# A change to a kernel

A Trainium2 kernel in raw Bass. Each change is traced through the code before it is run; then its result is given, and at the end why.

## The inputs

From the reference program:

~~~python
D_MODEL = 1024
BATCH = 1
SEQ = 256
DEPTH = 2
GRID_W = 64
CTX_LEN = 256
CHUNK = 128
Q_BLOCK = 128
RET_HEADS = 4
RET_DK = 32
RET_DV = 64
GLA_HEADS = 4
GLA_DK = 32
GLA_DV = 64
GLA_LOWRANK = 16
GLA_TAU = 16.0
DIFF_HEADS = 4
DIFF_DH = 64
ROPE_BASE = 10000.0
D_MIX = RET_HEADS * RET_DV + GLA_HEADS * GLA_DV + 2 * DIFF_HEADS * DIFF_DH
IN_WIDTHS = (RET_HEADS * RET_DK, RET_HEADS * RET_DK, RET_HEADS * RET_DV, RET_HEADS * RET_DV,
             GLA_HEADS * GLA_DK, GLA_HEADS * GLA_DK, GLA_HEADS * GLA_DV, GLA_HEADS * GLA_DV, GLA_LOWRANK,
             2 * DIFF_HEADS * DIFF_DH, 2 * DIFF_HEADS * DIFF_DH, 2 * DIFF_HEADS * DIFF_DH)
N_IN = 3088
N_EXPERTS = 64
TOP_K = 6
N_GROUPS = 8
TOPK_GROUPS = 4
D_EXPERT = 256
D_SHARED = 256
ROUTED_SCALE = 2.5
MOE_BLOCK = 128
EPS = 1e-6
kernel_name = 'hybrid_ret_gla_diffattn_moe_dit_block'
_drawn_inputs = setup_inputs
def setup_inputs(seed: int = 0) -> dict:
    key = jax.random.key(seed)
    ks = jax.random.split(key, 32)
    f32 = jnp.float32
    L, D = DEPTH, D_MODEL
    nrm = lambda k, shape, s: jax.random.normal(k, shape, f32) * s
    gamma = 1.0 - 2.0 ** (-5.0 - jnp.arange(RET_HEADS, dtype=f32))
    ret_logit0 = jnp.log(gamma) - jnp.log1p(-gamma)
    return {
        'x': nrm(ks[0], (BATCH, SEQ, D), 1.0),
        'c': nrm(ks[1], (BATCH, D), 1.0),
        'ctx': nrm(ks[2], (BATCH, CTX_LEN, D), 1.0),
        'c_ctx': nrm(ks[3], (D,), 1.0),
        'w_mod': nrm(ks[4], (L, D, 6 * D), 0.5 * D ** -0.5),
        'b_mod': nrm(ks[5], (L, 6 * D), 0.01),
        'g_pre_mix': 1.0 + nrm(ks[6], (L, D), 0.05),
        'g_post_mix': 1.0 + nrm(ks[7], (L, D), 0.05),
        'g_pre_ffn': 1.0 + nrm(ks[8], (L, D), 0.05),
        'g_post_ffn': 1.0 + nrm(ks[9], (L, D), 0.05),
        'w_in': nrm(ks[10], (L, D, N_IN), D ** -0.5),
        'w_out': nrm(ks[11], (L, D_MIX, D), D_MIX ** -0.5),
        'ret_decay_logit': ret_logit0[None, None, :] + nrm(ks[12], (L, 2, RET_HEADS), 0.1),
        'gla_w_gate': nrm(ks[13], (L, 2, GLA_LOWRANK, GLA_HEADS * GLA_DK), GLA_LOWRANK ** -0.5),
        'gla_b_gate': nrm(ks[14], (L, 2, GLA_HEADS * GLA_DK), 0.1),
        'gla_norm_g': 1.0 + nrm(ks[15], (L, GLA_DV), 0.05),
        'diff_lambda': nrm(ks[16], (L, 4, DIFF_DH), 0.1),
        'diff_norm_g': 1.0 + nrm(ks[17], (L, 2 * DIFF_DH), 0.05),
        'w_router': nrm(ks[18], (L, D, N_EXPERTS), D ** -0.5),
        'router_bias': nrm(ks[19], (L, N_EXPERTS), 0.01),
        'w_exp_gate': nrm(ks[20], (L, N_EXPERTS, D, D_EXPERT), D ** -0.5),
        'w_exp_up': nrm(ks[21], (L, N_EXPERTS, D, D_EXPERT), D ** -0.5),
        'w_exp_down': nrm(ks[22], (L, N_EXPERTS, D_EXPERT, D), D_EXPERT ** -0.5),
        'w_sh_gate': nrm(ks[23], (L, D, D_SHARED), D ** -0.5),
        'w_sh_up': nrm(ks[24], (L, D, D_SHARED), D ** -0.5),
        'w_sh_down': nrm(ks[25], (L, D_SHARED, D), D_SHARED ** -0.5),
    }
def setup_inputs(seed=0):
    import zlib
    import numpy as np
    out = dict(_drawn_inputs(seed))
    spreads = {}
    factors = {}
    for name, (base, spread) in spreads.items():
        noise = np.random.default_rng([zlib.crc32(name.encode()), seed]).standard_normal(out[name].shape)
        drawn = base * np.exp(spread * noise) if base else spread * noise
        out[name] = __import__('jax').numpy.asarray(drawn.astype(out[name].dtype))
    for name, factor in factors.items():
        out[name] = (out[name] * factor).astype(out[name].dtype)
    return out
~~~

## The kernel

This version passes the check below. Parts that the changes do not touch are left out, as marked.

~~~python
import math
from contextlib import ExitStack
import numpy as np
import concourse.bass as bass
from concourse import mybir
D = 1024
P = 128
KO = D // P
DEPTH = 2
SEQ = 256
CTX = 256
TOK = SEQ + CTX
TILES = TOK // P
GRID_W = 64
N_IN = 3088
NE = 64
TOPK = 6
# ... lines 18 to 21 left out
SLOTS = 64
SLOTW = 3 * KO * DE
NSLOT = 4
# ... lines 25 to 27 left out
GLA_SCALE = 32 ** -0.5
DIFF_SCALE = 64 ** -0.5
TAU = 16.0
# ... lines 31 to 36 stand in the diff
    n = tokens * TOPK // SLOTS
    return (n + NSLOT - 1) // NSLOT * NSLOT
def shape_constants():
# ... lines 40 to 43 left out
    def rope(dh):
        quarter, half = dh // 4, dh // 2
        dd = i % dh
        which, w = dd // half, dd % half
# ... lines 48 to 52 left out
        first = w < quarter
# ... lines 54 to 80 left out
    c["zero"] = np.zeros((P, 96), f)
    q = np.arange(SEQ)[None, None, :]
    k = (np.arange(2)[None, :, None] * P + i[:, None, None])
# ... lines 84 to 90 stand in the diff
for _k, _v in CONSTS.items():
    COFF[_k] = (_at, _v.shape[1])
    _at += _v.shape[1]
CWIDTH = _at
def hybrid_block(nc, x, c, ctx, c_ctx, w_mod, b_mod, g_pre_mix, g_post_mix, g_pre_ffn, g_post_ffn,
# ... lines 96 to 98 left out
    f32, u32, i32 = mybir.dt.float32, mybir.dt.uint32, mybir.dt.int32
    ALU, ACT, AX = mybir.AluOpType, mybir.ActivationFunctionType, mybir.AxisListType
    stack = ExitStack()
    sems = {}
    def sem(name):
        if name not in sems:
            sems[name] = stack.enter_context(nc.semaphore(name))
# ... lines 106 to 111 stand in the diff
        wreg = sb("wreg", 2 * SLOTW)
        qkreg = sb("qkreg", SLOTW)
        vreg = sb("vreg", SLOTW)
        areg = sb("areg", SLOTW)
        tmp = sb("tmp", 4096)
# ... lines 117 to 125 left out
        lamt = sb("lamt", DEPTH * 8)
# ... lines 127 to 129 left out
        mskt = sb("mskt", len(LEVELS) * P, mybir.dt.uint8)
        retc = sb("retc", DEPTH * 5 * 4)
        st = sb("st", 512)
# ... lines 133 to 142 stand in the diff
        ngt = sb("ngt", 1, i32, parts=1)
        eps = sb("eps", 1)
        bank = [stack.enter_context(nc.psum_tensor(f"bank{i}", [P, 512], f32)) for i in range(8)]
        def const(name, parts=P):
# ... lines 147 to 154 stand in the diff
        mixT = areg[:, 0:TILES * D].rearrange("p (k t) -> p k t", k=KO)
        slot = [wreg[:, 0:SLOTW], wreg[:, SLOTW:2 * SLOTW], qkreg[:, :], vreg[:, :]]
        qk = qkreg[:, :].rearrange("p (n t) -> p n t", t=TOK)
# ... lines 158 to 177 left out
        full = [sem(f"bank{i}_full") for i in range(8)]
        free = [sem(f"bank{i}_free") for i in range(8)]
        uses, where, turn = [0] * 8, {}, {"g": 0, "l": 0}
        pools = {"g": (0, 1, 2, 3, 4, 5), "l": (6, 7)}
        def bank_of(pe, key, pool="g"):
# ... lines 183 to 189 left out
        def done(ins, key):
            ins.then_inc(full[where[key][0]], 1)
        def product(eng, key):
            b, n = where[key]
            eng.wait_ge(full[b], n + 1)
            return bank[b]
        def release(ins, key):
            ins.then_inc(free[where[key][0]], 1)
        def taken(eng, key):
            b, n = where[key]
            eng.wait_ge(free[b], n + 1)
        def ge(eng, s, v):
            if not (isinstance(v, int) and v <= 0):
                eng.wait_ge(s, v)
        class Chain:
            def __init__(self, eng, name):
                self.eng, self.s, self.n = eng, sem(name), 0
            def __call__(self, ins):
                self.n += 1
                ins.then_inc(self.s, 1)
                self.eng.wait_ge(self.s, self.n)
            def mark(self, ins):
                self.n += 1
                ins.then_inc(self.s, 1)
            def wait(self):
                if self.n:
                    self.eng.wait_ge(self.s, self.n)
        BOOT_LOADS = 28
        def boot(eng):
            eng.wait_ge(sem("boot_loaded"), 16 * BOOT_LOADS)
        def last_use(l, i):
# ... lines 221 to 233 stand in the diff
            else:
                eng.wait_ge(sem(f"x_done{l - 1}"), t + 1)
        @block.tensor
        def _(pe):
            mm, tr = nc.tensor.matmul, nc.tensor.transpose
            boot(pe)
            pe.wait_ge(sem("cond_done"), 1)
            for l in range(DEPTH):
# ... lines 242 to 244 left out
                def loaded(i, n=1):
                    loads[i % 2] += 16 * n
                    pe.wait_ge(sem(f"w{l}_{i % 2}_loaded"), loads[i % 2])
# ... lines 248 to 250 left out
                for k in range(KO):
                    w = loaded(k).rearrange("p (j n k) -> p j n k", j=6, k=KO)
                    for j in range(6):
                        for o in range(KO):
                            at = (j * KO + o) * 2
# ... lines 256 to 457 left out
                def broadcast(j, s, key):
                    for half in range(2):
                        b = bank_of(pe, key + (half,))
                        for i in range(4):
                            last = mm(b[:, i * P:(i + 1) * P], mcol[:, j, half * 4 + i, s:s + 1].to_broadcast([P, P]),
                                      ident, start=True, stop=True)
# ... lines 464 to 509 left out
                done(last, ("rank", l))
                b = bank_of(pe, ("cnt", l))
                for t in range(nt):
# ... lines 513 to 519 stand in the diff
                done(mm(b[:, 0:NE], xcol.to_broadcast([NE, P]), const("exc_b", NE)[:, 0:NE], start=True, stop=True), ("xs", l))
                b = bank_of(pe, ("xe", l))
# ... lines 522 to 528 left out
                pe.wait_ge(sem(f"shared_h{l}"), 2)
                for t in range(nt):
                    for half in range(2):
                        b = bank_of(pe, ("sd", l, t, half))
                        for m in range(2):
                            last = mm(b[:, :], areg[:, 4096 + m * 512 + t * P:4096 + m * 512 + (t + 1) * P],
# ... lines 535 to 601 stand in the diff
        def _(sp):
            n = [0]
            def load(dst, src):
                n[0] += 1
                sp.dma_start(dst, src).then_inc(sem("boot_loaded"), 16)
# ... lines 607 to 626 left out
            for l in range(DEPTH):
# ... lines 628 to 642 left out
                for k in range(KO):
                    slot_free(k)
                    sp.dma_start(slot[k % 2], w_mod[l].rearrange("(p k) n -> p k n", k=KO)[:, k, :])\
                        .then_inc(sem(f"w{l}_{k % 2}_loaded"), 16)
                for i, (col, width) in enumerate(IN_LOADS):
                    slot_free(KO + i)
                    s = (KO + i) % 2
                    sp.dma_start(slot[s][:, 0:KO * width].rearrange("p (k n) -> p k n", k=KO),
                                 w_in[l].rearrange("(p k) n -> p k n", k=KO)[:, :, col:col + width])\
                        .then_inc(sem(f"w{l}_{s}_loaded"), 16)
                for half in range(2):
                    slot_free(13 + half)
                    s = (13 + half) % 2
                    sp.dma_start(slot[s][:, 0:4096].rearrange("p (k n) -> p k n", k=KO),
                                 w_out[l].rearrange("(p k) n -> p k n", k=KO)[:, :, half * 512:(half + 1) * 512])\
                        .then_inc(sem(f"w{l}_{s}_loaded"), 16)
                slot_free(15)
                for dst, src in ((slot[1][:, 0:2048], w_sh_gate[l].rearrange("(p k) n -> p (k n)", k=KO)),
                                 (slot[1][:, 2048:4096], w_sh_up[l].rearrange("(p k) n -> p (k n)", k=KO)),
                                 (slot[1][:, 4096:6144], w_sh_down[l].rearrange("(p m) n -> p (m n)", m=2))):
                    sp.dma_start(dst, src).then_inc(sem(f"w{l}_1_loaded"), 16)
                def expert(e, j):
# ... lines 665 to 671 stand in the diff
                sp.wait_ge(sem(f"h2_{l}"), nt)
                expert(2, 2)
# ... lines 674 to 677 left out
                with sp.Fori(1, HAND) as g:
                    for j in range(NSLOT):
                        sp.wait_ge(sem(f"down{l}"), (g - 1) * NSLOT + j + 1)
                        expert(g * NSLOT + j, j)
                sp.wait_ge(sem(f"routed{l}"), 1)
                ng = sp.value_load(ngt[0:1, 0:1], min_val=0, max_val=extra_blocks(nt * P) // NSLOT) + NE // NSLOT
                with sp.Fori(HAND, ng) as g:
                    for j in range(NSLOT):
                        e = sp.value_load(tab[0:1, bass.ds(g * NSLOT + j, 1)], min_val=0, max_val=NE - 1)
# ... lines 687 to 695 stand in the diff
            sp.wait_ge(sem("stored"), 32)
        @block.scalar
        def _(act):
            A = nc.scalar.activation
# ... lines 700 to 706 left out
            A(lamt[:, 4:8], lamt[:, 0:4], ACT.Exp).then_inc(sem("boot_exps"), 1)
            act.wait_ge(sem("boot_ready"), 1)
            for l in range(DEPTH):
                nt = nt_of(l)
                ntok = nt * P
                nx = extra_blocks(ntok)
                def copy(out_, in_, key, scale=1.0, func=ACT.Copy):
                    release(A(out_, in_, func, scale=scale), key)
                def root_mean_square(src, junk, s, name):
                    chain(A(junk, src, ACT.Square, accum_out=st[:, s:s + 1]))
                    A(st[:, s + 1:s + 2], st[:, s:s + 1], ACT.Sqrt, scale=1.0 / D, bias=eps[:, 0:1])\
                        .then_inc(sem(name), 1)
# ... lines 719 to 726 left out
                for t in range(TILES):
                    s = 0 if t < 2 else 1
                    for half in range(2):
                        key = ("t1", l, t, half)
                        b = product(act, key)
                        for i in range(4):
                            k = half * 4 + i
                            last = A(hT[:, k, t * P:(t + 1) * P], b[:, i * P:(i + 1) * P], ACT.Identity,
                                     scale=mcol[:, SC1, k, s:s + 1], bias=mcol[:, SH1, k, s:s + 1])
# ... lines 736 to 856 left out
                copy(rsc[:, 0:nt * NE], product(act, ("rt", l))[:, 0:nt * NE], ("rt", l), func=ACT.Sigmoid)
                for m in range(2):
# ... lines 859 to 902 stand in the diff
            TT, TS, STT = V.tensor_tensor, V.tensor_scalar, V.scalar_tensor_tensor
            link = Chain(dve, "dve_chain")
# ... lines 905 to 911 stand in the diff
            TS(small[:, 16:32], retl[:, :], 0.0, None, ALU.min)
            lp = tmp[:, 0:512].rearrange("p (n two a) -> p n two a", two=2, a=64)
            prod4 = tmp[:, 512:768].rearrange("p (n a) -> p n a", a=64)
            link(TT(prod4, lp[:, :, 0, :], lp[:, :, 1, :], ALU.mult))
            total(lamt[:, 0:4], prod4).then_inc(sem("boot_sums"), 1)
# ... lines 917 to 921 left out
            for l in range(DEPTH):
                TT(lamt[:, 8 + l:9 + l], e4[:, l, 1:2], e4[:, l, 0:1], ALU.subtract)
                TS(diffg[:, l * 128:(l + 1) * 128], diffg[:, l * 128:(l + 1) * 128], 1.0 - lam_init(l), None, ALU.mult)
                link(TT(r5[:, l, 0:2, :], zmin[:, l], lnz[:, l], ALU.subtract))
                TS(lamt[:, 8 + l:9 + l], lamt[:, 8 + l:9 + l], -lam_init(l), None, ALU.add)
# ... lines 927 to 939 stand in the diff
                    if t >= 2:
                        product(dve, ("t1", l, t - 2, 1))
# ... lines 942 to 956 left out
                for i, n in enumerate((RQ, RK, 4, 5, 6, 7, 8, 9, 10, 11)):
# ... lines 958 to 964 left out
                    TT(qk[:, n, 0:SEQ], qk[:, n, 0:SEQ], part, ALU.add).then_inc(sem(f"roped{l}"), 1)
                for t in range(TILES):
                    key = ("z", l, t)
                    dve.wait_ge(sem(f"lnz{l}"), t + 1)
# ... lines 969 to 974 stand in the diff
                    release(STT(attd[:, h, 0:nt, :], b[:, 0:ntok].rearrange("p (t a) -> p t a", t=nt), 2.0,
                                ident.unsqueeze(1).to_broadcast([P, nt, P]), ALU.mult, ALU.mult), key)
# ... lines 977 to 1022 left out
                for h in range(4):
# ... lines 1024 to 1033 left out
                    for kt in range(TILES):
                        key = ("rs", l, h, kt)
                        b = product(dve, key)
                        if kt < 2:
                            ins = TT(ratt(h, kt), b[:, 0:SEQ], D4[:, kt, 1, :], ALU.mult)
                        else:
                            at = 1024 + (kt - 2) * 512
# ... lines 1041 to 1107 left out
                row = const("row")
# ... lines 1109 to 1146 left out
                n6 = nt * TOPK
# ... lines 1148 to 1155 left out
                w6, rk, xs, q6, lo = (small[:, 512 + 24 * i:512 + 24 * i + n6] for i in range(5))
# ... lines 1157 to 1161 left out
                for m in range(2):
                    taken(dve, ("sh", l, m, 0))
                    key = ("sh", l, m, 1)
                    b = product(dve, key)
                    ins = TT(areg[:, 4096 + m * 512:4096 + m * 512 + ntok], areg[:, 5120 + m * 512:5120 + m * 512 + ntok],
# ... lines 1167 to 1173 stand in the diff
                link(total(rk, PR3))
                b = product(dve, ("cnt", l))
                release(V.tensor_copy(small[0:NE, 1:2], b[0:NE, 0:1]), ("cnt", l))
# ... lines 1177 to 1187 left out
                TS(small[0:NE, 128:128 + nx], row[0:NE, 0:nx], small[0:NE, 2:3], None, ALU.is_ge).then_inc(sem(f"ended{l}"), 1)
                b = product(dve, ("nx", l))
                release(V.tensor_copy(small[0:1, 3:4], b[0:1, 0:1]), ("nx", l))
# ... lines 1191 to 1202 left out
                    link(STT(q6, rk, float(SLOTS * j), q6, ALU.is_ge, ALU.add))
                STT(lo, q6, -float(SLOTS), rk, ALU.mult, ALU.add)
                link(TT(xs, xs, q6, ALU.add))
# ... lines 1206 to 1261 stand in the diff
                for t in range(nt):
                    s = 0 if t < 2 else 1
                    dve.wait_ge(sem(f"rms4_{l}"), t + 1)
                    link(V.reciprocal(st[:, 40 + t:41 + t], st[:, 25 + 2 * t:26 + 2 * t]))
                    f = areg[:, t * D:(t + 1) * D]
                    link(STT(f, f, st[:, 40 + t:41 + t], qkreg[:, s * D:(s + 1) * D], ALU.mult, ALU.mult))
                    TT(Xt[:, t, :], Xt[:, t, :], f, ALU.add).then_inc(sem(f"x_done{l}"), 1)
        @block.gpsimd
# ... lines 1270 to 1280 stand in the diff
                for t in range(nt):
                    pool.wait_ge(sem(f"h2_{l}"), t + 1)
                    pool.dma_start(h2d[l][t * P:(t + 1) * P, :], tmp[:, (t % 2) * D:(t % 2 + 1) * D])\
                        .then_inc(sem(f"h2_stored{l}"), 16)
                    pool.wait_ge(sem(f"h2_stored{l}"), 16 * (t + 1))
                pool.wait_ge(sem(f"routed{l}"), 1)
# ... lines 1287 to 1323 stand in the diff
def kernel(**inputs):
    import concourse.bacc as bacc
    from concourse.bass_utils import run_bass_kernel_spmd
# ... lines 1327 to 1336 left out
~~~

## The check

Each version is built for the chip and then run in the instruction-level simulator with its race detector on. The run must end, and the outputs must be finite and agree with the reference within bounds. A version can fail by a data race, a semaphore race, a deadlock, NaN or inf, wrong values, a read of memory that it has not written, or a refusal by the build. The simulator fills memory that was never written with NaN and refuses most reads of bytes that still belong to an earlier tile. The race detector takes semaphore waits and drains, with what follows from them, as order. Queue order serves between TensorE's matmuls and transposes, except in the row-tile case below; on another engine it does not order a compute instruction's write after an earlier compute instruction's read, whatever the distance. It also counts as data races, when nothing orders them, two engines on one PSUM bank and 32-partition quadrant, reads included; two matmuls from different row tiles of one tiling mode into one bank and quadrant; and two Pool instructions in which different Q7 cores both read or both write the same 16 partitions, the cores being counted from each operand's start partition. A wait on an engine's compute instruction covers its earlier compute instructions. Most reads of SBUF or PSUM bytes last written under another tensor's name are refused, padding included.

## Change 1, to the kernel above

~~~diff
--- before.py
+++ after.py
@@ -31,6 +31,7 @@
 ROUTED_SCALE = 2.5
 IN_LOADS = ((0, 768), (768, 768), (1536, 528), (2064, 512), (2576, 512))
 BIG = 1e30
+ROUND = 2.0 ** 23
 def lam_init(layer):
     return 0.8 - 0.6 * math.exp(-0.3 * layer)
 def extra_blocks(tokens):
@@ -84,7 +85,6 @@
     c["dist"] = (q - k).reshape(P, 2 * SEQ).astype(f)
     c["row"] = np.broadcast_to(np.arange(P, dtype=f), (P, P))
     c["tok1"] = (np.arange(TILES)[None, :] * P + i[:, None] + 1).astype(f)
-    c["pad"] = np.stack([i + SEQ * (2 - l) + 1 for l in range(DEPTH)], 1).astype(f)
     return c, np.concatenate(masks, 1).astype(f)
 CONSTS, MASKS = shape_constants()
 COFF, _at = {}, 0
@@ -106,6 +106,8 @@
         return sems[name]
     def sb(name, width, dt=f32, parts=P):
         return stack.enter_context(nc.sbuf_tensor(name, [parts, width], dt))
+    def nt_of(l):
+        return TILES if l < DEPTH - 1 else 2
     with stack:
         X = sb("X", TILES * D)
         hreg = sb("hreg", TILES * D)
@@ -133,10 +135,9 @@
         glrT = areg[0:LOWRANK + 1, 6144 - TOK:6144]
         rsc = hreg[:, 3072:4096]
         small = tmp[:, 3448:4096]
-        idx = sb("idx", NE + extra_blocks(TOK) + NSLOT, u32)
-        wsl = sb("wsl", NE + extra_blocks(TOK) + NSLOT)
-        idxb = sb("idxb", NSLOT, u32)
-        wb = sb("wb", NSLOT)
+        idx = sb("idx", (NE + extra_blocks(TOK) + NSLOT) // 2, u32)
+        idxb = sb("idxb", 2, u32)
+        back = sb("back", TILES * TOPK, u32)
         ei8 = sb("ei8", TILES * 8, u32)
         gi8 = sb("gi8", TILES * 8, u32)
         tab = sb("tab", NE + extra_blocks(TOK), i32, parts=1)
@@ -147,8 +148,15 @@
             at, w = COFF[name]
             return cst[0:parts, at:at + w]
         ident = const("ident")
-        h2d = [nc.dram_tensor(f"h2_rows{l}", (SEQ * (2 - l) + SLOTS, D), f32).ap() for l in range(DEPTH)]
-        accd = [nc.dram_tensor(f"acc_rows{l}", (SEQ * (2 - l) + SLOTS, D), f32).ap() for l in range(DEPTH)]
+        h2d = [nc.dram_tensor(f"h2_rows{l}", (nt_of(l) * P, D), f32).ap() for l in range(DEPTH)]
+        yd = [nc.dram_tensor(f"expert_rows{l}", ((NE + extra_blocks(nt_of(l) * P)) * SLOTS, D), f32).ap()
+              for l in range(DEPTH)]
+        xgb = [hreg[:, i * D:(i + 1) * D] for i in range(2)]
+        xTb = [hreg[:, (2 + i) * D:(3 + i) * D] for i in range(2)]
+        yb = [tmp[:, i * 512:(i + 1) * 512] for i in range(NSLOT)]
+        silub, hidb, hidTb = ([tmp[:, at + i * P:at + (i + 1) * P] for i in range(2)] for at in (2048, 2304, 2560))
+        NBACK = 8
+        backb = [(vreg[:, i * D:(i + 1) * D] if i < 6 else qkreg[:, (i - 4) * D:(i - 3) * D]) for i in range(NBACK)]
         Xt = X[:, :].rearrange("p (t d) -> p t d", t=TILES)
         hT = hreg[:, :].rearrange("p (k t) -> p k t", k=KO)
         mix = hreg[:, :].rearrange("p (t d) -> p t d", t=TILES)
@@ -221,13 +229,8 @@
             return {8: ("v", l, 0, 3), 9: ("v", l, 1, 3), 10: ("qk", l, DQ + 3), 11: ("qk", l, DK + 3),
                     12: ("v", l, 2, 3), 13: ("m", l, 0, nt_of(l) - 1)}[i]
         block = stack.enter_context(nc.Block())
-        def nt_of(l):
-            return TILES if l < DEPTH - 1 else 2
         def streams(l):
             return (0, 1) if l < DEPTH - 1 else (0,)
-        def shared_stored(eng, l):
-            for par in range(2):
-                eng.wait_ge(sem(f"sh_stored{l}_{par}"), 16 * nt_of(l) // 2)
         def x_ready(eng, l, t):
             if l == 0:
                 boot(eng)
@@ -513,7 +516,7 @@
                     last = mm(b[0:NE, 0:1], msk[:, t * NE:(t + 1) * NE], const("ones")[:, 0:1], start=(t == 0), stop=(t == nt - 1))
                 done(last, ("cnt", l))
                 nx = extra_blocks(ntok)
-                nbt = NE + nx + NSLOT
+                npr = (NE + nx + NSLOT) // 2
                 xcol = small[0:NE, 0:1]
                 pe.wait_ge(sem(f"xcol{l}"), 1)
                 b = bank_of(pe, ("xs", l))
@@ -535,67 +538,73 @@
                                       wd[:, m, half * 512:(half + 1) * 512], start=(m == 0), stop=(m == 1))
                         done(last, ("sd", l, t, half))
                 b = bank_of(pe, ("slot", l), "l")
-                Lh = hreg[:, 1536:3072].rearrange("p (n s) -> p n s", s=SLOTS)
-                for t in range(nt):
-                    pe.wait_ge(sem(f"onehots{l}"), t + 1)
-                    Hh = tmp[:, 2048:2048 + TOPK * 2 * nbt].rearrange("p (k a) -> p k a", k=TOPK)
-                    for k in range(TOPK):
-                        last = mm(b[0:SLOTS, 0:2 * nbt], Lh[:, t * TOPK + k, :], Hh[:, k, :],
-                                  start=(t == 0 and k == 0), stop=(t == nt - 1 and k == TOPK - 1))
-                    if t < nt - 1:
-                        last.then_inc(sem(f"slots_used{l}"), 1)
-                    else:
-                        done(last, ("slot", l))
+                Lh = hreg[:, 0:nt * TOPK * P].rearrange("p (n s) -> p n s", s=P)
+                Hh = tmp[:, 2048:2048 + nt * TOPK * npr].rearrange("p (n a) -> p n a", a=npr)
+                pe.wait_ge(sem(f"onehots{l}"), 1)
+                for i in range(nt * TOPK):
+                    last = mm(b[:, 0:npr], Lh[:, i, :], Hh[:, i, :], start=(i == 0), stop=(i == nt * TOPK - 1))
+                done(last, ("slot", l))
                 for i in range(8):
                     pe.wait_ge(free[i], uses[i])
                 pe.wait_ge(sem(f"routed{l}"), 1)
                 ng = pe.value_load(ngt[0:1, 0:1], min_val=0, max_val=nx // NSLOT) + NE // NSLOT
-                def tokens_T(b, par):
-                    ge(pe, sem(f"gathered{l}_{par}"), (b + 2 - par) * 8)
-                    ge(pe, sem(f"xT_copied{l}"), b - 1)
-                    xg = hreg[0:SLOTS, par * D:(par + 1) * D].rearrange("p (n k) -> p n k", k=KO)
-                    mm(bank[par][:, 0:SLOTS], xg[:, :, 0], ident[0:SLOTS, 0:SLOTS], start=True, stop=True)
+                def tokens_T(q, par):
+                    ge(pe, sem(f"gathered{l}_{par}"), (q + 2 - par) * 8)
+                    ge(pe, sem(f"xT0_copied{l}"), q)
+                    ge(pe, sem(f"xT1_copied{l}"), q)
+                    xg = xgb[par].rearrange("p (n k) -> p n k", k=KO)
+                    mm(bank[0][:, 0:P], xg[:, :, 0], ident, start=True, stop=True)
                     for k in range(1, KO):
-                        last = tr(bank[par][:, k * SLOTS:(k + 1) * SLOTS], xg[:, :, k], ident[0:SLOTS, 0:SLOTS])
+                        last = tr(bank[k // 4][:, k % 4 * P:(k % 4 + 1) * P], xg[:, :, k], ident)
                     last.then_inc(sem(f"xT{l}"), 1)
-                def gate_up(b, g, j):
-                    pe.wait_ge(sem(f"we{l}_{j}_loaded"), (g + 1) * 48)
-                    ge(pe, sem(f"xT_copied{l}"), b + 1)
-                    ge(pe, sem(f"hidden{l}"), b - 1)
-                    w = slot[j][:, 0:4096].rearrange("p (w k n m) -> p w k n m", w=2, k=KO, m=2)
-                    xT = hreg[:, 2048 + (j % 2) * 512:2560 + (j % 2) * 512].rearrange("p (k s) -> p k s", k=KO)
-                    for a in range(2):
+                def gate_up(b, j, ks):
+                    w = slot[j][:, 0:4096].rearrange("p (a k n) -> p a k n", a=2, k=KO)
+                    xT = xTb[j // 2].rearrange("p (k s) -> p k s", k=KO)[:, :, j % 2 * SLOTS:(j % 2 + 1) * SLOTS]
+                    for k in ks:
                         for m in range(2):
-                            for k in range(KO):
-                                last = mm(bank[2 + j % 2][:, (a * 2 + m) * SLOTS:(a * 2 + m + 1) * SLOTS],
-                                          w[:, a, k, :, m], xT[:, k, :], start=(k == 0), stop=(k == KO - 1))
-                    last.then_inc(sem(f"gate_up{l}"), 1)
+                            last = mm(bank[2 + j % 2][m * SLOTS:(m + 1) * SLOTS, 0:2 * P].rearrange("p (a n) -> p a n", a=2),
+                                      xT[:, k, :], w[:, :, k, m * P:(m + 1) * P], start=(k == 0), stop=(k == KO - 1))
+                    return last
+                def hidden_T(b, j):
+                    ge(pe, sem(f"hidden{l}"), b + 1)
+                    ge(pe, sem(f"hidT_copied{l}"), b - 1)
+                    mm(bank[4 + j % 2][:, 0:P], hidb[j % 2], ident, start=True, stop=True).then_inc(sem(f"hidT{l}"), 1)
                 def down(b, j):
-                    ge(pe, sem(f"hidden{l}"), b + 1)
-                    ge(pe, sem(f"y0_out{l}"), b - 1)
-                    ge(pe, sem(f"y1_out{l}"), b - 1)
+                    ge(pe, sem(f"hidT_copied{l}"), b + 1)
+                    ge(pe, sem(f"y_out{l}"), b - 1)
                     w = slot[j][:, 4096:6144].rearrange("p (m n) -> p m n", m=2)
-                    hid = hreg[:, 3072 + (j % 2) * 128:3200 + (j % 2) * 128]
-                    for half in range(2):
-                        for m in range(2):
-                            last = mm(bank[4 + 2 * (j % 2) + half][0:SLOTS, :], hid[:, m * SLOTS:(m + 1) * SLOTS],
+                    for m in range(2):
+                        for half in range(2):
+                            last = mm(bank[6 + j % 2][half * SLOTS:(half + 1) * SLOTS, :], hidTb[j % 2][:, m * SLOTS:(m + 1) * SLOTS],
                                       w[:, m, half * 512:(half + 1) * 512], start=(m == 0), stop=(m == 1))
                     last.then_inc(sem(f"down{l}"), 1)
                 def group(g):
                     for j in range(NSLOT):
                         b = g * NSLOT + j
-                        tokens_T(b + 1, (j + 1) % 2)
-                        gate_up(b, g, j)
-                        if not (isinstance(b, int) and b == 0):
+                        first = isinstance(b, int) and b == 0
+                        if j % 2:
+                            tokens_T(g * 2 + (j + 1) // 2, (j + 1) // 2 % 2)
+                        pe.wait_ge(sem(f"we{l}_{j}_loaded"), (g + 1) * 48)
+                        if j % 2 == 0:
+                            ge(pe, sem(f"xT0_copied{l}"), g * 2 + j // 2 + 1)
+                            ge(pe, sem(f"xT1_copied{l}"), g * 2 + j // 2 + 1)
+                        ge(pe, sem(f"hidden{l}"), b - 1)
+                        gate_up(b, j, range(KO // 2))
+                        if not first:
+                            hidden_T(b - 1, (j - 1) % NSLOT)
+                        gate_up(b, j, range(KO // 2, KO)).then_inc(sem(f"gate_up{l}"), 1)
+                        if not first:
                             down(b - 1, (j - 1) % NSLOT)
                 tokens_T(0, 0)
                 group(0)
                 with pe.Fori(1, ng) as g:
                     group(g)
+                hidden_T(ng * NSLOT - 1, NSLOT - 1)
                 down(ng * NSLOT - 1, NSLOT - 1)
-                pe.wait_ge(sem(f"y0_out{l}"), ng * NSLOT)
-                pe.wait_ge(sem(f"y1_out{l}"), ng * NSLOT)
-                pe.wait_ge(sem(f"xT_copied{l}"), ng * NSLOT + 1)
+                pe.wait_ge(sem(f"y_out{l}"), ng * NSLOT)
+                pe.wait_ge(sem(f"hidT_copied{l}"), ng * NSLOT)
+                pe.wait_ge(sem(f"xT0_copied{l}"), ng * 2 + 1)
+                pe.wait_ge(sem(f"xT1_copied{l}"), ng * 2 + 1)
                 for s in streams(l):
                     broadcast(GT2, s, ("bc", l, GT2, s))
         @block.sync
@@ -665,7 +674,7 @@
                     for at, w in ((0, w_exp_gate), (2048, w_exp_up)):
                         sp.dma_start(slot[j][:, at:at + 2048], w[l, bass.ds(e, 1)].rearrange("o (p k) n -> p (o k n)", k=KO))\
                             .then_inc(sem(f"we{l}_{j}_loaded"), 16)
-                    sp.dma_start(slot[j][:, 4096:6144], w_exp_down[l, bass.ds(e, 1)].rearrange("o (p m) n -> p (o m n)", m=2))\
+                    sp.dma_start(slot[j][:, 4096:6144].rearrange("p (m n) -> p m n", m=2), w_exp_down[l, bass.ds(e, 1)].rearrange("o (m p) n -> p (o m) n", m=2))\
                         .then_inc(sem(f"we{l}_{j}_loaded"), 16)
                 product(sp, ("m", l, 1, nt - 1))
                 expert(0, 0)
@@ -687,9 +696,6 @@
                         sp.wait_ge(sem(f"down{l}"), (g - 1) * NSLOT + j + 1)
                         expert(e, j)
                 ng_prev = ng
-                sp.wait_ge(sem(f"scattered{l}"), ng * NSLOT * 16)
-                sp.dma_start(areg[:, 0:nt * D].rearrange("p (t d) -> p t d", t=nt),
-                             accd[l][0:nt * P, :].rearrange("(t p) d -> p t d", p=P)).then_inc(sem(f"sums{l}"), 16)
             for t in range(2):
                 sp.wait_ge(sem(f"x_done{DEPTH - 1}"), t + 1)
                 sp.dma_start(out[0, t * P:(t + 1) * P, :], Xt[:, t, :]).then_inc(sem("stored"), 16)
@@ -859,44 +865,45 @@
                     key = ("sh", l, m, 0)
                     copy(areg[:, 5120 + m * 512:5120 + m * 512 + ntok], product(act, key)[:, 0:ntok], key, func=ACT.Silu)
                 for t in range(nt):
-                    act.wait_ge(sem(f"h2_stored{l}"), 16 * nt)
-                    if t >= 2:
-                        act.wait_ge(sem(f"sh_stored{l}_{t % 2}"), 16 * (t // 2))
                     for half in range(2):
                         key = ("sd", l, t, half)
-                        copy(tmp[:, (t % 2) * D + half * 512:(t % 2) * D + (half + 1) * 512], product(act, key)[:, :], key)
+                        copy(areg[:, t * D + half * 512:t * D + (half + 1) * 512], product(act, key)[:, :], key)
                     taken(act, ("sd", l, t, 1))
-                    act.dma_start(accd[l][t * P:(t + 1) * P, :], tmp[:, (t % 2) * D:(t % 2 + 1) * D])\
-                        .then_inc(sem(f"sh_stored{l}_{t % 2}"), 16)
-                shared_stored(act, l)
+                act.wait_ge(sem(f"h2_stored{l}"), 16 * nt)
                 act.wait_ge(sem(f"routed{l}"), 1)
                 ng = act.value_load(ngt[0:1, 0:1], min_val=0, max_val=nx // NSLOT) + NE // NSLOT
+                def copy_T(q, par):
+                    ge(act, sem(f"xT{l}"), q + 1)
+                    ge(act, sem(f"gate_up{l}"), 2 * q - 2)
+                    A(xTb[par][:, 0:512], bank[0][:, :], ACT.Copy).then_inc(sem(f"xT0_copied{l}"), 1)
                 def gate(b, j):
                     act.wait_ge(sem(f"gate_up{l}"), b + 1)
                     ge(act, sem(f"hidden{l}"), b - 1)
-                    A(hreg[:, 3328 + (j % 2) * 128:3456 + (j % 2) * 128], bank[2 + j % 2][:, 0:2 * SLOTS], ACT.Silu)\
-                        .then_inc(sem(f"gated{l}"), 1)
-                def y_out(b, j):
-                    ge(act, sem(f"down{l}"), b + 1)
-                    ge(act, sem(f"scattered{l}"), (b - 1) * 16)
-                    ge(act, sem(f"picked{l}"), 2 * (b + 1))
-                    A(tmp[0:SLOTS, (j % 2) * D:(j % 2) * D + 512], bank[4 + 2 * (j % 2)][0:SLOTS, :], ACT.Copy,
-                      scale=wb[0:SLOTS, j:j + 1]).then_inc(sem(f"y0_out{l}"), 1)
+                    A(silub[j % 2], bank[2 + j % 2][:, 0:P], ACT.Silu).then_inc(sem(f"gated{l}"), 1)
+                def store(b, j):
+                    ge(act, sem(f"y_out{l}"), b + 1)
+                    for half in range(2):
+                        act.dma_start(yd[l][bass.ds(b * SLOTS, SLOTS), half * 512:(half + 1) * 512],
+                                      yb[j][half * SLOTS:(half + 1) * SLOTS, :]).then_inc(sem(f"y_stored{l}_{j}"), 16)
                 def group(g):
                     for j in range(NSLOT):
                         b = g * NSLOT + j
+                        if j % 2:
+                            copy_T(g * 2 + (j + 1) // 2, (j + 1) // 2 % 2)
                         gate(b, j)
                         if not (isinstance(b, int) and b == 0):
-                            y_out(b - 1, (j - 1) % NSLOT)
+                            store(b - 1, (j - 1) % NSLOT)
+                copy_T(0, 0)
                 group(0)
                 with act.Fori(1, ng) as g:
                     group(g)
-                y_out(ng * NSLOT - 1, NSLOT - 1)
+                store(ng * NSLOT - 1, NSLOT - 1)
+                act.wait_ge(sem(f"down{l}"), ng * NSLOT)
                 for s in streams(l):
                     read_row(qkreg[:, s * D:(s + 1) * D], ("bc", l, GT2, s))
-                act.wait_ge(sem(f"sums{l}"), 16)
-                for t in range(nt):
-                    root_mean_square(areg[:, t * D:(t + 1) * D], tmp[:, 3072:4096], 24 + 2 * t, f"rms4_{l}")
+                for t in range(nt):
+                    act.wait_ge(sem(f"added{l}"), (t + 1) * TOPK)
+                    root_mean_square(areg[:, t * D:(t + 1) * D], tmp[:, 2048:3072], 24 + 2 * t, f"rms4_{l}")
         @block.vector
         def _(dve):
             V = nc.vector
@@ -905,7 +912,7 @@
             def total(out_, in_):
                 return V.tensor_reduce(out_, in_, AX.X, ALU.add)
             V.memset(eps[:, :], EPS)
-            V.memset(areg[0:SLOTS, 0:D], 0.0).then_inc(sem("zeroed"), 1)
+            V.memset(areg[:, 0:512], 0.0).then_inc(sem("zeroed"), 1)
             boot(dve)
             V.tensor_copy(mskt[:, :], hreg[:, 0:len(LEVELS) * P])
             STT(small[:, 0:16], retl[:, :], -1.0, retl[:, :], ALU.mult, ALU.min)
@@ -927,13 +934,12 @@
                 TS(r5[:, l, 2, :], r5[:, l, 1, :], -1.0, None, ALU.mult)
                 last = TS(r5[:, l, 3:5, :], r5[:, l, 0:2, :], float(SEQ), None, ALU.mult)
             link(last)
-            dve.wait_ge(sem("padded"), 16 * 2 * DEPTH)
             V.tensor_copy(lamt[:, 12:13], lamt[:, 8:9]).then_inc(sem("boot_ready"), 1)
             for l in range(DEPTH):
                 nt = nt_of(l)
                 ntok = nt * P
                 nx = extra_blocks(ntok)
-                nbt = NE + nx + NSLOT
+                npr = (NE + nx + NSLOT) // 2
                 def normalised(t):
                     dve.wait_ge(sem(f"rms1_{l}"), t + 1)
                     link(V.reciprocal(st[:, 32 + t:33 + t], st[:, 2 * t + 1:2 * t + 2]))
@@ -969,6 +975,8 @@
                     b = product(dve, key)
                     a = 1024 + (t % 2) * 512
                     release(STT(la[:, t, :], b[:, 0:256], 0.0, tmp[:, a:a + 256], ALU.min, ALU.subtract), key)
+                if l == 0:
+                    dve.wait_ge(sem("cleared"), 16 * DEPTH)
                 for h in range(4):
                     key = ("gs", l, "d", h)
                     b = product(dve, key)
@@ -1167,7 +1175,7 @@
                              b[:, 0:ntok], ALU.mult)
                     release(ins, key)
                     taken(dve, key)
-                    V.tensor_copy(lamt[:, 14:15], lamt[:, 8:9]).then_inc(sem(f"shared_h{l}"), 1)
+                    dve.sem_inc(sem(f"shared_h{l}"), 1)
                 b = product(dve, ("rank", l))
                 release(TT(PR4, OH, per(b[:, 0:nt * NE], NE).unsqueeze(2).to_broadcast(full4), ALU.mult), ("rank", l))
                 taken(dve, ("rank", l))
@@ -1206,56 +1214,72 @@
                 link(STT(per(xs, TOPK), per(xs, TOPK), float(NE - 1), e6, ALU.add, ALU.subtract))
                 link(STT(xs, q6, 0.0, xs, ALU.is_gt, ALU.mult))
                 link(TT(per(xs, TOPK), per(xs, TOPK), e6, ALU.add))
-                Lh = hreg[:, 1536:1536 + n6 * SLOTS].rearrange("p (n s) -> p n s", s=SLOTS)
-                TT(Lh, row[:, 0:SLOTS].unsqueeze(1).to_broadcast([P, n6, SLOTS]), lo.unsqueeze(2).to_broadcast([P, n6, SLOTS]),
-                   ALU.is_equal)
-                Hh = tmp[:, 2048:2048 + TOPK * 2 * nbt].rearrange("p (k a) -> p k a", k=TOPK)
-                for t in range(nt):
-                    if t:
-                        dve.wait_ge(sem(f"slots_used{l}"), t)
-                    shape = [P, TOPK, nbt]
-                    link(TT(Hh[:, :, 0:nbt], row[:, 0:nbt].unsqueeze(1).to_broadcast(shape),
-                            xs[:, t * TOPK:(t + 1) * TOPK].unsqueeze(2).to_broadcast(shape), ALU.is_equal))
-                    link(TT(Hh[:, :, nbt:2 * nbt], Hh[:, :, 0:nbt],
-                            w6[:, t * TOPK:(t + 1) * TOPK].unsqueeze(2).to_broadcast(shape), ALU.mult))
-                    TS(Hh[:, :, 0:nbt], Hh[:, :, 0:nbt], const("tok1")[:, t:t + 1], None, ALU.mult)\
-                        .then_inc(sem(f"onehots{l}"), 1)
+                link(STT(rk, xs, float(SLOTS), lo, ALU.mult, ALU.add))
+                V.tensor_copy(back[:, 0:n6], rk)
+                link(TS(q6, xs, 0.5, -0.25, ALU.mult, ALU.add))
+                link(TS(q6, q6, ROUND, None, ALU.add))
+                link(TS(q6, q6, -ROUND, None, ALU.add))
+                link(STT(lo, q6, -2.0 * SLOTS, rk, ALU.mult, ALU.add))
+                Lh = hreg[:, 0:n6 * P].rearrange("p (n s) -> p n s", s=P)
+                TT(Lh, row[:, :].unsqueeze(1).to_broadcast([P, n6, P]), lo.unsqueeze(2).to_broadcast([P, n6, P]), ALU.is_equal)
+                Hh = tmp[:, 2048:2048 + n6 * npr]
+                H3 = Hh.rearrange("p (n a) -> p n a", a=npr)
+                link(TT(H3, row[:, 0:npr].unsqueeze(1).to_broadcast([P, n6, npr]), q6.unsqueeze(2).to_broadcast([P, n6, npr]),
+                        ALU.is_equal))
+                H4 = Hh.rearrange("p (t a) -> p t a", t=nt)
+                TT(H4, H4, const("tok1")[:, 0:nt].unsqueeze(2).to_broadcast([P, nt, TOPK * npr]), ALU.mult)\
+                    .then_inc(sem(f"onehots{l}"), 1)
                 key = ("slot", l)
                 b = product(dve, key)
-                link(TS(rsc[0:SLOTS, 512:512 + nbt], b[0:SLOTS, 0:nbt], 0.0, const("pad")[0:SLOTS, l:l + 1], ALU.is_equal, ALU.mult))
-                link(STT(rsc[0:SLOTS, 640:640 + nbt], b[0:SLOTS, 0:nbt], -1.0, rsc[0:SLOTS, 512:512 + nbt], ALU.add, ALU.add))
-                release(V.tensor_copy(wsl[0:SLOTS, 0:nbt], b[0:SLOTS, nbt:2 * nbt]), key)
-                V.tensor_copy(idx[0:SLOTS, 0:nbt], rsc[0:SLOTS, 640:640 + nbt]).then_inc(sem(f"routed{l}"), 1)
+                link(TS(rsc[:, 512:512 + npr], b[:, 0:npr], -1.0, 0.0, ALU.add, ALU.max))
+                release(V.tensor_copy(idx[:, 0:npr], rsc[:, 512:512 + npr]), key)
+                taken(dve, key)
+                dve.sem_inc(sem(f"routed{l}"), 1)
                 dve.wait_ge(sem(f"routed{l}"), 1)
-                shared_stored(dve, l)
+                dve.wait_ge(sem(f"h2_stored{l}"), 16 * nt)
                 ng = dve.value_load(ngt[0:1, 0:1], min_val=0, max_val=nx // NSLOT) + NE // NSLOT
-                def copy_T(b, par):
-                    ge(dve, sem(f"xT{l}"), b + 1)
-                    ge(dve, sem(f"gate_up{l}"), b - 1)
-                    V.tensor_copy(hreg[:, 2048 + par * 512:2560 + par * 512], bank[par][:, :]).then_inc(sem(f"xT_copied{l}"), 1)
+                def copy_T(q, par):
+                    ge(dve, sem(f"xT{l}"), q + 1)
+                    ge(dve, sem(f"gate_up{l}"), 2 * q - 2)
+                    V.tensor_copy(xTb[par][:, 512:1024], bank[1][:, :]).then_inc(sem(f"xT1_copied{l}"), 1)
                 def hidden(b, j):
                     ge(dve, sem(f"gated{l}"), b + 1)
+                    ge(dve, sem(f"hidT{l}"), b - 1)
+                    TT(hidb[j % 2], silub[j % 2], bank[2 + j % 2][:, P:2 * P], ALU.mult).then_inc(sem(f"hidden{l}"), 1)
+                def hidden_T(b, j):
+                    ge(dve, sem(f"hidT{l}"), b + 1)
                     ge(dve, sem(f"down{l}"), b - 1)
-                    TT(hreg[:, 3072 + (j % 2) * 128:3200 + (j % 2) * 128], hreg[:, 3328 + (j % 2) * 128:3456 + (j % 2) * 128],
-                       bank[2 + j % 2][:, 2 * SLOTS:4 * SLOTS], ALU.mult).then_inc(sem(f"hidden{l}"), 1)
-                def y_out(b, j):
+                    V.tensor_copy(hidTb[j % 2], bank[4 + j % 2][:, 0:P]).then_inc(sem(f"hidT_copied{l}"), 1)
+                def y_out(b, g, j):
                     ge(dve, sem(f"down{l}"), b + 1)
-                    ge(dve, sem(f"scattered{l}"), (b - 1) * 16)
-                    ge(dve, sem(f"picked{l}"), 2 * (b + 1))
-                    TS(tmp[0:SLOTS, (j % 2) * D + 512:(j % 2 + 1) * D], bank[5 + 2 * (j % 2)][0:SLOTS, :],
-                       wb[0:SLOTS, j:j + 1], None, ALU.mult).then_inc(sem(f"y1_out{l}"), 1)
+                    ge(dve, sem(f"y_stored{l}_{j}"), g * 32)
+                    V.tensor_copy(yb[j], bank[6 + j % 2][:, :]).then_inc(sem(f"y_out{l}"), 1)
                 def group(g):
                     for j in range(NSLOT):
                         b = g * NSLOT + j
-                        copy_T(b + 1, (j + 1) % 2)
+                        first = isinstance(b, int) and b == 0
+                        if j % 2:
+                            copy_T(g * 2 + (j + 1) // 2, (j + 1) // 2 % 2)
+                        if not first:
+                            hidden_T(b - 1, (j - 1) % NSLOT)
                         hidden(b, j)
-                        if not (isinstance(b, int) and b == 0):
-                            y_out(b - 1, (j - 1) % NSLOT)
+                        if not first:
+                            y_out(b - 1, g if j else g - 1, (j - 1) % NSLOT)
                 copy_T(0, 0)
                 group(0)
                 with dve.Fori(1, ng) as g:
                     group(g)
-                y_out(ng * NSLOT - 1, NSLOT - 1)
+                hidden_T(ng * NSLOT - 1, NSLOT - 1)
+                y_out(ng * NSLOT - 1, ng - 1, NSLOT - 1)
+                for t in range(nt):
+                    taken(dve, ("sd", l, t, 0))
+                    taken(dve, ("sd", l, t, 1))
+                    for k in range(TOPK):
+                        i = t * TOPK + k
+                        dve.wait_ge(sem(f"back{l}_{i % NBACK}"), 16 * (i // NBACK + 1))
+                        f = areg[:, t * D:(t + 1) * D]
+                        STT(f, backb[i % NBACK], w6[:, i:i + 1], f, ALU.mult, ALU.add).then_inc(sem(f"added{l}"), 1)
+                        dve.wait_ge(sem(f"added{l}"), i + 1)
                 for s in streams(l):
                     taken(dve, ("bc", l, GT2, s, 0))
                     taken(dve, ("bc", l, GT2, s, 1))
@@ -1270,11 +1294,12 @@
         def _(pool):
             G = nc.gpsimd
             pool.wait_ge(sem("zeroed"), 1)
+            pool.wait_ge(sem("modded0"), 1)
             for l in range(DEPTH):
-                n = nt_of(l) * P
-                for dst in (h2d[l], accd[l]):
-                    pool.dma_start(dst[n:n + SLOTS, :], areg[0:SLOTS, 0:D]).then_inc(sem("padded"), 16)
-            pool.wait_ge(sem("padded"), 16 * 2 * DEPTH)
+                n = extra_blocks(nt_of(l) * P) * SLOTS // P
+                pool.dma_start(yd[l][NE * SLOTS:, :].rearrange("(p n) (h a) -> p (n h) a", p=P, h=2),
+                               areg[:, 0:512].unsqueeze(1).to_broadcast([P, 2 * n, 512])).then_inc(sem("cleared"), 16)
+                pool.wait_ge(sem("cleared"), 16 * (l + 1))
             for l in range(DEPTH):
                 nt = nt_of(l)
                 nx = extra_blocks(nt * P)
@@ -1287,37 +1312,31 @@
                 ng = pool.value_load(ngt[0:1, 0:1], min_val=0, max_val=nx // NSLOT) + NE // NSLOT
                 def waited():
                     pool.sem_inc(sem(f"turns{l}"), 1)
-                def gather(b, j):
-                    G.tensor_copy(wb[0:SLOTS, j:j + 1], wsl[0:SLOTS, bass.ds(b, 1)]).then_inc(sem(f"picked{l}"), 1)
-                    G.tensor_copy(idxb[0:SLOTS, j:j + 1], idx[0:SLOTS, bass.ds(b, 1)]).then_inc(sem(f"picked{l}"), 1)
-                    ge(pool, sem(f"picked{l}"), 2 * (b + 1))
-                    ge(pool, sem(f"xT{l}"), b - 1)
+                def gather(q, par):
+                    ge(pool, sem(f"xT{l}"), q - 1)
+                    G.tensor_copy(idxb[:, par:par + 1], idx[:, bass.ds(q, 1)]).then_inc(sem(f"picked{l}"), 1)
+                    ge(pool, sem(f"picked{l}"), q + 1)
                     waited()
-                    par = j % 2
-                    G.indirect_dma_start(hreg[0:SLOTS, par * D:(par + 1) * D], None, h2d[l],
-                                         bass.IndirectOffsetOnAxis(ap=idxb[0:SLOTS, j:j + 1], axis=0))\
+                    G.indirect_dma_start(xgb[par], None, h2d[l], bass.IndirectOffsetOnAxis(ap=idxb[:, par:par + 1], axis=0))\
                         .then_inc(sem(f"gathered{l}_{par}"), 16)
-                def scatter(b, j):
-                    ge(pool, sem(f"y0_out{l}"), b + 1)
-                    ge(pool, sem(f"y1_out{l}"), b + 1)
-                    ge(pool, sem(f"scattered{l}"), b * 16)
-                    waited()
-                    par = j % 2
-                    G.indirect_dma_start(accd[l], bass.IndirectOffsetOnAxis(ap=idxb[0:SLOTS, j:j + 1], axis=0),
-                                         tmp[0:SLOTS, par * D:(par + 1) * D], None, compute_op=ALU.add)\
-                        .then_inc(sem(f"scattered{l}"), 16)
-                def group(g):
-                    for j in range(NSLOT):
-                        b = g * NSLOT + j
-                        gather(b + 1, (j + 1) % NSLOT)
-                        if not (isinstance(b, int) and b == 0):
-                            scatter(b - 1, (j - 1) % NSLOT)
                 gather(0, 0)
-                shared_stored(pool, l)
-                group(0)
+                gather(1, 1)
                 with pool.Fori(1, ng) as g:
-                    group(g)
-                scatter(ng * NSLOT - 1, NSLOT - 1)
+                    for par in range(2):
+                        gather(g * 2 + par, par)
+                for par in range(2):
+                    gather(ng * 2 + par, par)
+                for j in range(NSLOT):
+                    pool.wait_ge(sem(f"y_stored{l}_{j}"), ng * 32)
+                for par in range(2):
+                    pool.wait_ge(sem(f"gathered{l}_{par}"), (ng + 1) * 16)
+                pool.wait_ge(sem(f"down{l}"), ng * NSLOT)
+                waited()
+                for i in range(nt * TOPK):
+                    if i >= NBACK:
+                        pool.wait_ge(sem(f"added{l}"), i - NBACK + 1)
+                    G.indirect_dma_start(backb[i % NBACK], None, yd[l], bass.IndirectOffsetOnAxis(ap=back[:, i:i + 1], axis=0))\
+                        .then_inc(sem(f"back{l}_{i % NBACK}"), 16)
 _INS = ['x', 'c', 'ctx', 'c_ctx', 'w_mod', 'b_mod', 'g_pre_mix', 'g_post_mix', 'g_pre_ffn', 'g_post_ffn', 'w_in',
         'w_out', 'ret_decay_logit', 'gla_w_gate', 'gla_b_gate', 'gla_norm_g', 'diff_lambda', 'diff_norm_g',
         'w_router', 'router_bias', 'w_exp_gate', 'w_exp_up', 'w_exp_down', 'w_sh_gate', 'w_sh_up', 'w_sh_down']
~~~

### Trace

1. Hunks in order.
- `ROUND` added; constant `pad` removed; `nt_of` moved up.
- `idx` halved, `idxb` width 2, new `back`; `wsl`, `wb` removed.
- `h2d` unpadded; `accd` replaced by `yd`; views `xgb`, `xTb` in `hreg`; `yb`, `silub`, `hidb`, `hidTb` in `tmp`; `backb` in `vreg` and `qkreg`.
- `shared_stored` removed.
- PE: one slot group; pairwise `tokens_T` on banks 0-1; `gate_up` 2-3, `hidden_T` 4-5, `down` 6-7.
- SP: new down-weight layout; `sums` load removed.
- ACT: `sd` copies into `areg`; `copy_T`, `store`; junk moved to `tmp[:, 2048:3072]`.
- DVE: memset now on `areg[:, 0:512]`; `padded` wait replaced by a later `cleared` wait; `sem_inc` for `shared_h` and `routed`; new index arithmetic; expert loop; weighted sums.
- Pool: clears `yd`; pair gathers; gather-back.

2. Sizes. Layer 0: 512·6/64 = 48 extra blocks, npr = (64+48+4)/2 = 58; layer 1: 24, npr = 46. `Lh` takes 24·128 = 3072 columns of `hreg`, ending where `rsc` starts. `Hh` takes 2048 to 2048+24·58 = 3440, below `small` at 3448. `hidTb` ends at 2816. ng is at most 12+16 = 28; Pool's last gather is q = 57, the last column of `idx`. Stores reach block 111, row 7167 of 7168. All in bounds.

3. Does the clear of `yd` race with `areg`? Pool reads `areg[:, 0:512]` after `zeroed` and `modded0`. DVE waits `cleared` ≥ 32 only before the `attd` writes of layer 0. Pool waits 16 before the second DMA, so each count is exact. Which earlier instructions write `areg[:, 0:512]`, and who increments `modded0`, is in lines left out. The clear precedes ACT's stores through `cleared` → DVE → `routed` → ACT. Rows below NE·64 are all stored, since ng ≥ 16.

4. `sem_inc` on DVE. Both follow `taken(dve, key)`, which waits for the completion of the released instruction, so the sequencer increment is a true completion signal. The unlinked `V.tensor_copy(back[:, 0:n6], rk)` is earlier on DVE and is covered by the wait on the `idx` copy.

5. Index arithmetic. `rk` = xs·64 + lo. `q6` = xs/2 − 0.25: for xs = 4, 1.75 rounds to 2; for xs = 5, 2.25 rounds to 2. For xs = 0, −0.25 + 2^23 lies just under 2^23, where spacing is 0.5; it is a tie between 2^23 − 0.5 and 2^23, and ties-to-even picks 2^23, giving 0. `lo` = rk − 128·q6 lies in 0..127. `STT(lo, q6, ...)` writes `lo` after three linked instructions, which cover the earlier read. Empty slots give max(0−1, 0) = token 0, finite and never gathered back.

6. Do the one-hots overwrite live data? `Lh` at `hreg[:, 0:3072]` now starts at column 0. `OH`, `PR4` and `msk` are placed in lines left out. Later, gathers write `xgb` after `routed`, which follows the slot product, so PE has finished reading `Lh` and `Hh`.

7. The `sd` copies into `areg[:, t*D:...]` end at 4096; PE reads the shared hidden at 4096-5120. Disjoint. Earlier readers of `areg[0:4096]` as `mixT` are PE matmuls that precede the `sd` products; other readers are left out.

8. `gathered` counts. `(q + 2 - par) * 8`: q = 0 → 16, q = 1 → 16, q = 2 → 32, q = 2ng → 16(ng+1). Pool issues ng+1 gathers per parity, each after `xT ≥ q−1`, which means `tokens_T(q−2)` has read `xgb[par]` and the previous gather no longer reads `idxb`. The last gather, q = 2ng+1, needs xT ≥ 2ng; PE makes 2ng+1. One DMA per semaphore is in flight.

9. Banks 0-1. `tokens_T(q)` waits both copies ≥ q. `copy_T(q)` waits xT ≥ q+1 and `gate_up ≥ 2q−2`, covering blocks 2q−4 and 2q−3, the readers of `xTb[q%2]`. `gate_up` for odd j relies on the even block's wait for the same pair. Parity `j // 2` equals q%2.

10. Banks 2-3, accumulation. m = 0 writes partitions 0-63, m = 1 partitions 64-127, each with `start=(k == 0)`. The Trainium skill, "PSUM — Partial Sum Buffer", says groups in different quadrants of a bank are independent, and warns only about groups sharing a quadrant; these share none. The interleaved `hidden_T` targets bank 4 or 5. All contractions span 128 rows, so no row tiles arise. ACT reads in `gate(b)`, DVE reads after `gated ≥ b+1`, PE rewrites after `hidden ≥ b−1`. `down` in banks 6-7 has the same quadrant split and waits `y_out ≥ b−1`.

11. Layout. `hidb[m·64+s, n]` is hidden feature m·128+n; the product with `ident` gives `hidTb[n, m·64+s]`, matching the load `(m p) n -> p m n`. `store` maps half h from partitions h·64 to columns h·512. Consistent.

12. Deadlock? PE order: gate_up(b) first half, hidden_T(b−1), second half, down(b−1). DVE: copy_T, hidden_T(b−1), hidden(b), y_out(b−1). At b = 1, PE `tokens_T(1)` needs copies ≥ 1, done. `hidden_T(0)` needs hidden ≥ 1, done in the previous trip. `down(0)` needs DVE `hidden_T(0)`, which needs hidT ≥ 1. ACT `store(b−1)` needs down(b−1), independent of later ACT work. SP's weights for b+4 need down(b). No cycle.

13. `y_stored{j}`. Two DMAs add 16 each; waits are 32·g, and the next pair is issued after `y_out`, which itself waited 32·g. For j = 0 the call passes g−1 with slot 3: block 4g−1 waits 32(g−1). Exact.

14. Entry. `yb`, at `tmp[0:2048]`, is first written after `h2_stored ≥ 16·nt` on DVE. `silub` follows `routed` on ACT. PE waits all `free[i]` before direct bank use.

15. Tail. Gather-back writes `vreg` (slot 3) and `qkreg[2048:4096]` (slot 2) after `down ≥ 4ng`, covering PE's weight reads. ACT's `read_row` writes `qkreg[0:2048]` after the same wait; disjoint from `backb`. Reuse waits `added ≥ i−7`; each `back` semaphore has one DMA in flight. Junk at `tmp[2048:3072]` overlaps `hidb` and `hidTb`, ordered by `added`, which follows DVE's loop, and by `down`. `w6` at `tmp[3960:3984]` survives. The removed `scattered` wait on SP guarded the `sums` load; SP's gating of the next layer's loads is left out, and slots 0-1 were last read by PE only.

16. Layer 1 against layer 0's tail: `qk` and `vreg` writes follow `x_done0`, which follows all `added` reads.

17. No fault is shown by the printed lines. The riskiest new accesses are the clear's read of `areg[:, 0:512]`, closed only by `dve.wait_ge(sem("cleared"), 16 * DEPTH)`, and the gather-back into weight slots, closed by `pool.wait_ge(sem(f"down{l}"), ng * NSLOT)`. The version is expected to pass, with a data race through left-out lines as the main remaining risk.

Verdict before the run: it passes the check (chance of passing: 62 in 100).

### Result

The version passed the check.

## Why change 1 passed

A near version failed with a data race:

~~~text
RaceCondition: Single-core race (core 0)
WRITE(lamt) without proper synchronization with prior op WRITE(lamt) which is DVE instruction #722, but this WRITE is only synchronized with DVE instructions through #721.
Prior Instruction I-6804 : DVE TensorCopy wait:S[dve_chain]>=166 out=[dt.float32@lamt_set+14:[[16, 128], [1, 1]]] in=[dt.float32@lamt_set+8:[[16, 128], [1, 1]]]  update:S[added0]++1
Current Instruction I-6805 : DVE TensorCopy out=[dt.float32@lamt_set+14:[[16, 128], [1, 1]]] in=[dt.float32@lamt_set+8:[[16, 128], [1, 1]]]  update:S[summed0]++1
~~~

From that version to this one (the hunks that bear on the fault; 5 others are left out):

~~~diff
--- before.py
+++ after.py
@@ -903,5 +903,5 @@
                     read_row(qkreg[:, s * D:(s + 1) * D], ("bc", l, GT2, s))
                 for t in range(nt):
-                    act.wait_ge(sem(f"summed{l}"), t + 1)
+                    act.wait_ge(sem(f"added{l}"), (t + 1) * TOPK)
                     root_mean_square(areg[:, t * D:(t + 1) * D], tmp[:, 2048:3072], 24 + 2 * t, f"rms4_{l}")
         @block.vector
@@ -1276,8 +1279,6 @@
                         dve.wait_ge(sem(f"back{l}_{i % NBACK}"), 16 * (i // NBACK + 1))
                         f = areg[:, t * D:(t + 1) * D]
-                        ins = STT(f, backb[i % NBACK], w6[:, i:i + 1], f, ALU.mult, ALU.add)
-                        link(ins)
-                        V.tensor_copy(lamt[:, 14:15], lamt[:, 8:9]).then_inc(sem(f"added{l}"), 1)
-                    V.tensor_copy(lamt[:, 14:15], lamt[:, 8:9]).then_inc(sem(f"summed{l}"), 1)
+                        STT(f, backb[i % NBACK], w6[:, i:i + 1], f, ALU.mult, ALU.add).then_inc(sem(f"added{l}"), 1)
+                        dve.wait_ge(sem(f"added{l}"), i + 1)
                 for s in streams(l):
                     taken(dve, ("bc", l, GT2, s, 0))
~~~

The exposed place is the new weighted sum on DVE, where six `STT` instructions per tile read and rewrite the same `f`, and both ACT and Pool need a signal.

The near version signalled with marker copies into `lamt[:, 14:15]`. Inside the `k` loop, `link(ins)` on the next `STT` covered the previous marker. After k = 5 the `added` copy (I-6804, DVE #722) was followed directly by the `summed` copy (I-6805), which has no wait. The last wait, `dve_chain>=166`, reached only #721.

The rule comes from the message and the check: a DVE write after a DVE write to the same bytes needs a wait that covers the first, or an explicit drain between them; queue order does not count. Both copies store the same `lamt[:, 8:9]`, so harm on a chip is unlikely (not run).

This version drops both markers. The `STT` carries the `added` increment, and `dve.wait_ge(sem(f"added{l}"), i + 1)` orders each sum before the next. The Trainium skill, "VectorE: DVE Perf Modes", states that a same-engine read-after-write is unsafe without such a guard. ACT waits `(t + 1) * TOPK`, that is 6, 12, 18, 24 in layer 0, each reached when the last sum of tile t completes.

The same marker copy in the earlier passing kernel stood behind `taken(dve, key)`, a wait on a later DVE instruction that covers the previous copy.

The trace in hindsight. No step traced the place that the near version exposes: step 15 used `added` for Pool's buffer reuse and for ordering the junk region, and never quoted `dve.wait_ge(sem(f"added{l}"), i + 1)` or ACT's `(t + 1) * TOPK` wait. Step 17 therefore ranked other accesses as riskiest. The forecast rested on the counts in steps 8 to 13 and 15, which recount correctly. Steps 3, 6, 7, 15 and 16 rested on left-out lines. The pass settles those doubts for the simulator on these inputs: no race on `areg[:, 0:512]`, `Lh` or the weight slots.

To carry over. When a change adds a loop that accumulates in place on DVE and signals other engines, check that each instruction's completion is waited on before the next access to the same bytes. If dummy copies carry the signals, check the loop exit, where two of them can write one scratch cell with no wait between.
